# A change to a kernel

A Trainium2 kernel in raw Bass. Each change is traced through the code before it is run; then its result is given, and at the end why.

## The inputs

From the reference program:

~~~python
D_MODEL = 1024
BATCH = 1
SEQ = 256
DEPTH = 1
CONV_CH = 512
CONV_WIDTH = 31
N_HEADS = 8
HEAD_DIM = 64
ATTN_W = N_HEADS * HEAD_DIM
MOBA_BLOCK = 256
MOBA_TOPK = 3
Q_CHUNK = 128
N_EXPERTS = 32
TOP_K = 4
D_FF = D_MODEL
SWIGLU_LIMIT = 7.0
SWIGLU_ALPHA = 1.702
MOE_ROWS = 256
N_IN = 2 * CONV_CH + 3 * ATTN_W + 2 * D_MODEL
EPS = 1e-6
kernel_name = "hybrid_conformer_moba_moe_block"
_drawn_inputs = setup_inputs
def setup_inputs(seed: int = 0) -> dict:
    key = jax.random.key(seed)
    ks = jax.random.split(key, 20)
    L, D, C, A, E, F = DEPTH, D_MODEL, CONV_CH, ATTN_W, N_EXPERTS, D_FF
    n = jax.random.normal
    f32 = jnp.float32
    return {
        "x": n(ks[0], (BATCH, SEQ, D), f32),
        "norm1_g": 1.0 + 0.01 * n(ks[1], (L, D), f32),
        "w_in": n(ks[2], (L, D, N_IN), f32) * D ** -0.5,
        "b_gates": 0.01 * n(ks[3], (L, 2 * D), f32),
        "conv_dw": n(ks[4], (L, CONV_WIDTH, C), f32) * CONV_WIDTH ** -0.5,
        "conv_dw_b": 0.01 * n(ks[5], (L, C), f32),
        "conv_ln_g": 1.0 + 0.01 * n(ks[6], (L, C), f32),
        "conv_ln_b": 0.01 * n(ks[7], (L, C), f32),
        "w_conv_out": n(ks[8], (L, C, D), f32) * C ** -0.5,
        "q_norm_g": 1.0 + 0.01 * n(ks[9], (L, HEAD_DIM), f32),
        "k_norm_g": 1.0 + 0.01 * n(ks[10], (L, HEAD_DIM), f32),
        "w_attn_out": n(ks[11], (L, A, D), f32) * A ** -0.5,
        "w_out": n(ks[12], (L, D, D), f32) * D ** -0.5,
        "norm2_g": 1.0 + 0.01 * n(ks[13], (L, D), f32),
        "w_router": n(ks[14], (L, D, E), f32) * D ** -0.5,
        "b_router": 0.01 * n(ks[15], (L, E), f32),
        "w_up_gate": n(ks[16], (L, E, D, 2 * F), f32) * D ** -0.5,
        "b_up_gate": 0.01 * n(ks[17], (L, E, 2 * F), f32),
        "w_down": n(ks[18], (L, E, F, D), f32) * F ** -0.5,
        "b_down": 0.01 * n(ks[19], (L, E, D), f32),
    }
def setup_inputs(seed=0):
    import zlib
    import numpy as np
    out = dict(_drawn_inputs(seed))
    spreads = {}
    factors = {'norm1_g': 2.987,
     'b_gates': 8.0,
     'conv_dw_b': 8.72,
     'conv_ln_g': 68.217,
     'conv_ln_b': 76.35,
     'q_norm_g': 22.674,
     'k_norm_g': 8.0,
     'b_router': 10.332,
     'b_up_gate': 25.768,
     'b_down': 95.153,
     'norm2_g': 12.052}
    for name, (base, spread) in spreads.items():
        noise = np.random.default_rng([zlib.crc32(name.encode()), seed]).standard_normal(out[name].shape)
        drawn = base * np.exp(spread * noise) if base else spread * noise
        out[name] = __import__('jax').numpy.asarray(drawn.astype(out[name].dtype))
    for name, factor in factors.items():
        out[name] = (out[name] * factor).astype(out[name].dtype)
    return out
~~~

## The kernel

This version passes the check below. Parts that the changes do not touch are left out, as marked.

~~~python
import concourse.bass as bass
from concourse import mybir
from contextlib import ExitStack
F32 = mybir.dt.float32
F32R = mybir.dt.float32r
I32 = mybir.dt.int32
U32 = mybir.dt.uint32
ALU = mybir.AluOpType
ACT = mybir.ActivationFunctionType
AX = mybir.AxisListType
P = 128
T = 256
MT = T // P
D = 1024
KD = D // P
CC = 512
KC = CC // P
TAPS = 31
WARM = 13
HEADS = 8
HD = 64
E = 32
TOPK = 4
FF = 1024
# ... lines 25 to 31 left out
ITEMS = TOPK * T // SLOTS + E
# ... lines 33 to 37 left out
UPS = 2
DOWNS = 1
# ... lines 40 to 44 left out
def hybrid_block(nc, x, norm1_g, w_in, b_gates, conv_dw, conv_dw_b, conv_ln_g, conv_ln_b, w_conv_out,
                 q_norm_g, k_norm_g, w_attn_out, w_out, norm2_g, w_router, b_router,
                 w_up_gate, b_up_gate, w_down, b_down, out):
    ctx = ExitStack()
    with ctx:
# ... lines 50 to 56 left out
        UP_EVEN, EVEN_AT = sb_placed("up_even", KD * 2 * FF)
        UP_ODD, ODD_AT = sb_placed("up_odd", KD * 2 * FF)
        DOWN_EVEN, DOWN_AT = sb_placed("down_even", KD * D)
        DOWN_ODD, ODD_DOWN_AT = sb_placed("down_odd", KD * D)
        up = [r[:, :].rearrange("p (k n) -> p k n", k=KD) for r in (UP_EVEN, UP_ODD)]
        down = [r[:, :].rearrange("p (k n) -> p k n", k=KD) for r in (DOWN_EVEN, DOWN_ODD)]
        REG_U, REG_E = DOWN_ODD[:, 0:2048], DOWN_ODD[:, 4096:8192]
        E_AT = ODD_DOWN_AT + 4 * 4096
        REG_H = sb("reg_h", [P, 2048])
        REG_M = sb("reg_m", [P, 1280])
        REG_R = sb("reg_r", [P, 1152])
        slots = [REG_E, DOWN_EVEN[:, 0:4096], DOWN_EVEN[:, 4096:8192]]
# ... lines 69 to 80 left out
        ao_r = [part(n, ODD_AT, 4096 + 1024 * i, 1024)[:, :].rearrange("p (k t) -> p k t", k=KC)
                for i, n in enumerate(("ao_hi", "ao_lo"))]
        def tmp(at, n, **kw):
            v = UP_ODD[:, at:at + n]
            return v.rearrange("p (a b) -> p a b", **kw) if kw else v
        gates = tmp(0, 4096, a=16)
        xg = tmp(0, 2048, a=KD)
        squares = tmp(0, 1024)
        x_squares = tmp(2048, 1024)
        qn = tmp(2048, 1024, a=MT)
        kn = tmp(3072, 1024, a=MT)
        aT = tmp(4096, 1024, a=KC)
        cv = tmp(6144, 1024, a=KC)
        xc = tmp(7168, 1024, a=KC)
# ... lines 95 to 102 stand in the diff
        prod = REG_R[:, 0:512].rearrange("p (a b) -> p a b", a=2)
        hx = REG_H[:, :].rearrange("p (m d) -> p m d", m=MT)
        uT = REG_U.rearrange("p (k t) -> p k t", k=KD)
        mixT = uT
        def features(m):
            return hx[:, m, :].rearrange("t (f k) -> t k f", k=KD)
        def columns(t, n):
            return t.rearrange("p (f c) -> p f c", c=KD)[:, :, 4 * n:4 * n + 4]
        def u2T_half(m, b):
            return (u2T[:, 0:4, :], (u2T[:, 4:8, :], u2T_second)[m == 1 and b == 0])[m != b]
# ... lines 113 to 118 stand in the diff
        past = REG_R[0:E, 1024:1024 + ITEMS]
        ACT_A, ACT_B, ACT_C = [REG_M[:, 256 * i:256 * i + 256] for i in range(3)]
        actT = REG_R[:, 896:1152].rearrange("p (r s) -> p r s", r=KD)
        XT = REG_R[:, 0:KD * SLOTS].rearrange("p (k s) -> p k s", k=KD)
        hot = REG_R[:, 512:512 + MT * SLOTS].rearrange("p (m s) -> p m s", m=MT)
        hotg = REG_R[:, 640:896].rearrange("p (m s) -> p m s", m=MT)
        outs = UP_EVEN[:, 0:2048].rearrange("p (m d) -> p m d", m=MT)
        bdown = REG_M[0:2 * E, 768:1280]
        gT = sb("gates_t", [2 * E, T])
        wr = REG_M[:, 0:KD * E].rearrange("p (k e) -> p k e", k=KD)
        ident = sb("ident", [P, P])
        tri = REG_M[:, 768:768 + P]
        ones = REG_M[:, 896:896 + P]
# ... lines 132 to 135 left out
        dwT = REG_M[:, 256:256 + KC * TAPS].rearrange("p (c w) -> p c w", c=KC)
        epst = sb("epst", [P, 1])
        st = sb("st", [P, 24])
        ssqk = sb("ssqk", [P, 2 * MT * HEADS])
        rqk = sb("rqk", [P, 2 * MT * HEADS])
        steep = sb("steep", [P, MT * HEADS])
# ... lines 142 to 145 left out
        brt = REG_M[:, 516:516 + E]
        lg = REG_M[:, 256:256 + MT * (E + 4)].rearrange("p (m e) -> p m e", m=MT)
        kept = REG_M[:, 665:665 + MT * (E + 4)].rearrange("p (m e) -> p m e", m=MT)
        ev = REG_M[:, 380:380 + MT * E].rearrange("p (m e) -> p m e", m=MT)
        top = REG_M[:, 633:633 + 16 * MT].rearrange("p (m a j) -> p m a j", m=MT, a=2)
        gt4 = REG_M[:, 444:444 + MT * TOPK].rearrange("p (m j) -> p m j", m=MT)
        gate = sb("gate", [P, MT, E])
        msk = REG_M[:, 452:452 + MT * E].rearrange("p (m e) -> p m e", m=MT)
        pos = sb("pos", [P, MT, E])
        steps_over = REG_M[0:E, 548:548 + MAX_TILES]
        wide = REG_M[0:E, 556:556 + 1]
        key = REG_M[0:E, 557:557 + 4]
        turn = REG_M[0:E, 561:561 + 1]
        before = REG_M[0:E, 562:562 + E]
        at_turn = REG_M[0:E, 594:594 + E + 1]
        exp_col = REG_M[0:E, 630:630 + 3]
        by_turn = REG_M[0:E, 627:627 + 2]
        later = REG_M[0:E, 629:629 + 1]
        cum = sb("cum", [1, TABLE], I32)
        pick = sb("pick", [P, E])
# ... lines 166 to 171 left out
        u2T = nc.alloc_sbuf_tensor_at("u2t", [P, KD * P], F32, offset=nc.sbuf_base - 4 * KD * P)[:, :].rearrange("p (k t) -> p k t", k=KD)
        hotT = sb("hotT", [P, MT, P], F32R)
        bgc = par[:, 0:16]
        dwb, lng, lnb = par[:, 16:20], par[:, 20:24], par[:, 24:28]
        qg, kg = par[:, 28:29], par[:, 29:30]
        bank = [ctx.enter_context(nc.psum_tensor(f"bank{i}", [P, 512], F32)) for i in range(8)]
        UP, ROWS, GA, YB = bank[0:4]
        GT = ROWS[2 * E:4 * E, T:2 * T]
        def up_columns(a, k, q):
# ... lines 181 to 187 stand in the diff
        def sems(names):
            return [sem(n) for n in names.split()]
        g0_rest = sem("g0_rest")
        par_in, g1_in, small_in, bup_in, bdown_in, out_sem = sems("par_in g1_in small_in bup_in bdown_in out_sem")
        x_in = [sem(f"x_in{m}") for m in range(MT)]
        half_in = [[sem(f"half_in{s}_{b}") for b in range(2)] for s in range(2)]
        first_half_used = sem("first_half_used")
        g0_in = [sem(f"g0_in{c}") for c in range(4)]
        up_in = [[sem(f"up_in{a}_{c}") for c in range(UPS)] for a in range(2)]
        up_row = {j: sem(f"up_row{j}") for j in (0, 1, 2, 4, 5, 6)}
        first_row = [sem(f"first_row{k}") for k in range(7)]
        last_up = [sem(f"last_up{c}") for c in range(UPK)]
        last_in = [sem(f"last_in{c}") for c in range(5)]
        down_in = [[sem(f"down_in{a}_{c}") for c in range(DOWNS)] for a in range(2)]
        pool_const, expert_const = sems("pool_const expert_const")
        act_step, dve_step, pool_step = sems("act_step dve_step pool_step")
        bank_full = [sem(f"bank_full{i}") for i in range(4)]
        bank_free = [sem(f"bank_free{i}") for i in range(4)]
        ssx, rstd_ready, rstd_row, u_ready, par_full, par_ready = sems("ssx rstd_ready rstd_row u_ready par_full par_ready")
        w_hi_ready, w_lo_ready, u_hi_ready, u_lo_ready = sems("w_hi_ready w_lo_ready u_hi_ready u_lo_ready")
        mix_hi, mix_lo, cv_hi, cv_lo, o_hi = sems("mix_hi mix_lo cv_hi cv_lo o_hi")
        q_copied, qk_std, rqk_ready, qk_scaled, qkT_full, qkT_ready = sems("q_copied qk_std rqk_ready qk_scaled qkT_full qkT_ready")
        s_full, nmx_ready, exp_done, rsm_ready = sems("s_full nmx_ready exp_done rsm_ready")
# ... lines 211 to 219 stand in the diff
        xt_ready, scattered_left, scattered, hotT_full, hotT_ready = sems("xt_ready scattered_left scattered hotT_full hotT_ready")
        up_done = [sem(f"up_done{c}") for c in range(UPS)]
        down_left = sem("down_left")
        down_done = [sem(f"down_done{c}") for c in range(DOWNS)]
        clip_ready, lin_ready, sigm_ready, act_ready, actT_ready = sems("clip_ready lin_ready sigm_ready act_ready actT_ready")
        y_high, y_ready, moe_step = sems("y_high y_ready moe_step")
        out_first, out_second = sems("out_first out_second")
        block = ctx.enter_context(nc.Block())
# ... lines 228 to 291 left out
        def out_used(eng, quarter):
            if quarter < 3:
                eng.wait_ge(out_quarter, quarter + 1)
            else:
                full(eng, U_OUT + 3)
        @block.sync
        def _(sp):
            for m in range(MT):
                sp.dma_start(hx[:, m, :], x[m * P:(m + 1) * P, :]).then_inc(x_in[m], 16)
            def up_part(a, c, n):
# ... lines 302 to 311 stand in the diff
                             w_up_gate[e, :, :].rearrange("(p k) n -> p (k n)", k=KD)[:, n * first:n * end]
                             ).then_inc(up_in[a][first // UPK], 16)
            def load_down(a, first, end, e):
# ... lines 315 to 320 stand in the diff
                sp.dma_start(UP_EVEN[:, n * k + first:n * k + end],
                             w_up_gate[0, :, :].rearrange("(p k) n -> p (k n)", k=KD)[:, n * k + first:n * k + end]
                             ).then_inc(first_row[k], 16)
            def load_half(i, b):
                if i >= 3:
                    half_used(sp, i - 2, b)
                sp.dma_start(w_half(i, b)[2], half_source(i, b)).then_inc(half_in[(i - 1) % 2][b], 16)
            def load_parameters():
# ... lines 329 to 337 left out
                sp.dma_start(wr[:], w_router.rearrange("(p k) n -> p k n", k=KD)).then_inc(small_in, 16)
            first = w_whole(0)[2]
            for c in range(4):
                sp.dma_start(first[:, 2 * c:2 * c + 2, 0:256], win[:, 2 * c:2 * c + 2, 0:256]).then_inc(g0_in[c], 16)
            sp.dma_start(first[:, :, 256:512], win[:, :, 256:512]).then_inc(g0_rest, 16)
# ... lines 343 to 347 left out
            load_down(1, 1, 4, 1)
            sp.dma_start(up_part(0, 3, 4 * FF), w_up_gate[0, :, :].rearrange("(p k) n -> p (k n)", k=KD)[:, 12 * FF:16 * FF]
                         ).then_inc(first_row[6], 16)
            for i in range(3, CONV_W):
                for b in range(2):
                    load_half(i, b)
                if i in (3, 4):
                    load_up_rows(1, 3 + i, 4 + i, 1)
                if i == 5:
# ... lines 357 to 369 stand in the diff
            sp.wait_ge(cv_lo, 2)
            load_up_rows(1, 3, 4, 1)
            load_half(OUT_W + 1, 0)
            load_first_row(0)
            load_half(OUT_W + 1, 1)
            sp.wait_ge(mix_ready, 4)
            load_up_rows(1, 0, 1, 1)
            sp.wait_ge(mix_lo, 4)
            load_down(1, 0, 1, 1)
            out_used(sp, 0)
            load_down(0, 0, 1, 0)
            out_used(sp, 1)
            load_up_rows(1, 1, 2, 1)
            load_down(0, 1, 2, 0)
            out_used(sp, 2)
# ... lines 385 to 394 stand in the diff
                return sp.value_load(cum[0:1, bass.ds(t + T_FIRST, 1)], min_val=1, max_val=ITEMS - 1)
            def fetch_up(a, e, items):
                n = UPK * 2 * FF
                for c in range(UPS):
                    sp.wait_ge(up_done[c], items)
                    sp.dma_start(up_part(a, c, n), w_up_gate[bass.ds(e, 1), :, :].rearrange("e (p k) n -> p (e k n)", k=KD)[:, n * c:n * c + n]
                                 ).then_inc(up_in[a][c], 16)
            def fetch_third_up(a, items):
                n = 2 * FF
                for j, k in enumerate(FIRST_ROWS):
# ... lines 405 to 407 left out
                    first, end = (6, 8) if k == 7 else (k, k + 1)
                    sp.dma_start((UP_EVEN, UP_ODD)[a][:, n * first:n * end],
                                 w_up_gate[2, :, :].rearrange("(p k) n -> p (k n)", k=KD)[:, n * first:n * end]
                                 ).then_inc(up_in[a][k // UPK], 16)
            def fetch_down(a, e, items):
                n = DOWNK * D
                for c in range(DOWNS):
                    sp.wait_ge(down_done[c], items)
                    sp.dma_start(down_part(a, c, n), w_down[bass.ds(e, 1), :, :].rearrange("e (p r) n -> p (e r n)", r=KD)[:, n * c:n * c + n]
                                 ).then_inc(down_in[a][c], 16)
            def fetch_last_up(a, e, items):
                n = 2 * FF
                src = w_up_gate[bass.ds(e, 1), :, :].rearrange("e (p k) n -> p (e k n)", k=KD)
                sp.wait_ge(up_done[0], items)
                sp.dma_start(up_part(a, 0, UPK * n), src[:, 0:UPK * n]).then_inc(up_in[a][0], 16)
                sp.wait_ge(up_done[1], items)
                for c in range(UPK):
                    sp.dma_start(up_part(a, UPK + c, n), src[:, n * (UPK + c):n * (UPK + c + 1)]).then_inc(last_up[c], 16)
            def fetch_last_down(a, e, items):
                n = 2 * D
                sp.wait_ge(down_done[DOWNS - 1], items)
                src = w_down[bass.ds(e, 1), :, :].rearrange("e (p r) n -> p (e r n)", r=KD)
                for c in range(3):
                    sp.dma_start(down_part(a, c, n), src[:, n * c:n * c + n]).then_inc(last_in[c], 16)
                for half in range(2):
                    pair = [t.rearrange("p (r n) -> p r n", r=2)[:, :, 512 * half:512 * half + 512]
                            for t in (down_part(a, 3, n), src[:, 3 * n:4 * n])]
                    sp.dma_start(pair[0], pair[1]).then_inc(last_in[3 + half], 16)
# ... lines 436 to 444 left out
            load_down(0, 0, 4, 2)
            sp.wait_ge(cum_ready, 1)
            fetch(3, 1, fetch_down)
            with sp.Fori(2, E // 2 - 1) as pair:
                for a in range(2):
                    fetch(sp.snap(2 * pair + a), a, fetch_down)
# ... lines 451 to 457 left out
        def _(pool):
# ... lines 459 to 461 left out
            nc.gpsimd.affine_select(out=ident[:], in_=ones[:], compare_op=ALU.is_equal, fill=0.0,
                                    base=0, pattern=[[-1, P]], channel_multiplier=1).then_inc(pool_const, 1)
            nc.gpsimd.affine_select(out=tri[:], in_=ones[:], compare_op=ALU.is_gt, fill=0.0,
                                    base=0, pattern=[[1, P]], channel_multiplier=-1).then_inc(pool_const, 1)
            nc.gpsimd.iota(iota[:], [[1, T + 1]], base=0, channel_multiplier=0,
                           allow_small_or_imprecise_dtypes=True).then_inc(pool_const, 1)
# ... lines 468 to 472 left out
            nc.gpsimd.affine_select(out=dist[:, 0:P], in_=dist[:, 0:P], compare_op=ALU.is_ge, fill=FAR,
                                    base=0, pattern=[[-1, P]], channel_multiplier=1).then_inc(pool_const, 1)
            nc.gpsimd.affine_select(out=dist[:, P:3 * P], in_=dist[:, P:3 * P], compare_op=ALU.is_ge, fill=FAR,
                                    base=P, pattern=[[-1, T]], channel_multiplier=1).then_inc(pool_const, 1)
            nc.gpsimd.memset(hp, 0.0).then_inc(pool_const, 1)
            for h in range(HEADS):
                nc.gpsimd.memset(steep[:].rearrange("p (m h) -> p m h", m=MT)[:, :, h:h + 1], -2.0 ** (8.0 * (h + 1) / HEADS)).then_inc(slopes_set, 1)
# ... lines 480 to 488 left out
            for q in range(4):
                pool.wait_ge(pool_const, 6 + 2 * q)
                nc.gpsimd.tensor_copy(pick[q * E:(q + 1) * E, :], ident[0:E, 0:E]).then_inc(pool_const, 1)
                pool.wait_ge(pool_const, 7 + 2 * q)
                nc.gpsimd.memset(quarter_of[q * E:(q + 1) * E, q * SLOTS:(q + 1) * SLOTS], 1.0).then_inc(pool_const, 1)
            pool.wait_ge(pool_const, 14)
            pool.wait_ge(par_in, 16 * 8)
            pool.wait_ge(small_in, 32)
            nc.gpsimd.tensor_tensor(wr, wr, g2c[:].unsqueeze(2).to_broadcast([P, KD, E]), ALU.mult).then_inc(wr_ready, 1)
        @block.scalar
        def _(act):
# ... lines 500 to 505 left out
            act.wait_ge(pool_const, 1)
# ... lines 507 to 510 left out
            nc.scalar.activation(st[:, 2:4], st[:, 0:2], ACT.Sqrt, bias=epst[:], scale=1.0 / D).then_inc(ssx, 1)
            def weights_high(i, b):
# ... lines 513 to 519 left out
                nc.scalar.activation(hi, w, ACT.Identity).then_inc(w_hi_ready, 1)
            weights_high(0, 1)
            for half in range(2):
                act.wait_ge(u_ready, half + 1)
                ks = slice(4 * half, 4 * half + 4)
                nc.scalar.activation(u_r[0][half], uT[:, ks, :], ACT.Identity).then_inc(u_hi_ready, 1)
# ... lines 526 to 528 left out
            nc.scalar.activation(aT[:, 2:4, :], bank[(U_G + 1) % 4][:].rearrange("p (a b) -> p a b", a=2),
                                 ACT.Identity).then_inc(bank_free[(U_G + 1) % 4], 1)
# ... lines 531 to 539 left out
            for i, t in enumerate((qn, kn)):
                for m in range(MT):
                    u = U_G + 4 + 2 * i + m
                    full(act, u)
                    nc.scalar.activation(t[:, m, :], bank[u % 4][:], ACT.Identity).then_inc(q_copied, 1)
                    for h in range(HEADS):
# ... lines 546 to 553 left out
            for m in range(MT):
                u = U_G + 8 + m
                full(act, u)
                nc.scalar.activation(vv[:, m, :], bank[u % 4][:], ACT.Identity).then_inc(bank_free[u % 4], 1)
# ... lines 558 to 565 left out
            for i in range(16):
                if i == 1:
                    act.wait_ge(par_ready, 4)
                    for j in range(4):
                        t, m = divmod(j, 2)
                        act.wait_ge(qkT_full, j + 1)
                        nc.scalar.activation((qT, kT)[t][:, :, m * P:(m + 1) * P], bank[4 + j][:].rearrange("p (a b) -> p a b", a=4),
                                             ACT.Identity, scale=(qg, kg)[t]).then_inc(qkT_ready, 1)
                h = i - EXPS
                if 0 <= h < HEADS:
# ... lines 576 to 582 left out
                if 0 <= h < HEADS:
                    act.wait_ge(rsm_ready, h + 1)
                    s = sc[h % 3]
                    nc.scalar.activation(s[:, 0:P], s[:, 0:P], ACT.Identity, scale=rsm[:, h % 2, 0:1]).then_inc(p_scaled, 1)
                    nc.scalar.activation(s[:, P:3 * P], s[:, P:3 * P], ACT.Identity, scale=rsm[:, h % 2, 1:2]).then_inc(p_scaled, 1)
                h = i - EXPS - 2
                if 0 <= h < HEADS:
# ... lines 590 to 592 left out
                    nc.scalar.activation(pT[h % 2], T_BANK[:, 0:384].rearrange("p (a b) -> p a b", a=3),
                                         ACT.Identity).then_inc(t_read, 1)
                c, odd = divmod(i - EXPS - 4, 2)
                if 0 <= c < KC and not odd:
                    act.wait_ge(pv_done, 2 * c + 2)
                    nc.scalar.activation(ao_r[0][:, c, :], O_BANK[:, 0:T], ACT.Identity).then_inc(o_hi, 1)
                if i % 4 >= 2 and i < 12:
                    gate_bank(2 * (i // 4) + i % 2, ACT.Identity)
# ... lines 601 to 608 left out
            nc.scalar.activation(gates[:, 0:12, :], gates[:, 0:12, :], ACT.Sigmoid).then_inc(gates_ready, 1)
# ... lines 610 to 614 left out
            for c in range(KC):
# ... lines 616 to 618 left out
            for b in range(2):
                act.wait_ge(cT_ready, 2 * b + 2)
                nc.scalar.activation(cv_r[0][:, 2 * b:2 * b + 2, :], cv[:, 2 * b:2 * b + 2, :], ACT.Identity).then_inc(cv_hi, 1)
# ... lines 622 to 625 left out
            for b in range(4):
                act.wait_ge(mix_ready, b + 1)
# ... lines 628 to 630 left out
                nc.scalar.activation(m_r[0][b], mixT[:, 2 * b:2 * b + 2, :], ACT.Identity).then_inc(mix_hi, 1)
# ... lines 632 to 635 left out
            for m in range(MT):
                freed(act, U_OUT + m)
                step(nc.scalar.activation(squares2, columns(hx[:, m, :], 0), ACT.Square, accum_out=st[:, 22 + m:23 + m]))
            step(nc.scalar.activation(st[:, 20:22], st[:, 22:24], ACT.Identity, bias=epst[:], scale=1.0 / D))
            for m in range(MT):
                freed(act, U_OUT + 2 + m)
                step(nc.scalar.activation(squares2, columns(hx[:, m, :], 1), ACT.Square, accum_out=st[:, 12 + m:13 + m]))
                nc.scalar.activation(st[:, 14 + m:15 + m], st[:, 12 + m:13 + m], ACT.Sqrt, bias=st[:, 20 + m:21 + m], scale=1.0 / D).then_inc(std2, 1)
                if m == 0:
                    u = U_U2T + 2
# ... lines 646 to 651 stand in the diff
                nc.scalar.activation(gt4[:, m, :], top[:, m, 0, 0:TOPK], ACT.Exp, bias=st[:, 16 + m:17 + m],
                                     accum_out=st[:, 18 + m:19 + m]).then_inc(expg, 1)
            for m in range(MT):
                nc.scalar.activation(ev[:, m, :], lg[:, m, 0:E], ACT.Exp, bias=st[:, 16 + m:17 + m]).then_inc(expg, 1)
            act.wait_ge(gt_full, 1)
            nc.scalar.activation(gT[:], GT, ACT.Identity).then_inc(gt_copied, 1)
            act.wait_ge(cum_ready, 1)
            for half in range(2):
                act.dma_start(bdown[half * E:(half + 1) * E, :], b_down[:, 512 * half:512 * half + 512]).then_inc(bdown_in, 16)
            items = act.value_load(cum[0:1, E:E + 1], min_val=1, max_val=ITEMS - 1)
            with act.Fori(0, items) as n:
# ... lines 663 to 666 left out
                for half, done in enumerate((down_left, down_done[DOWNS - 1])):
                    act.wait_ge(done, n + 1)
                    r = slice(half * 64, half * 64 + 64)
                    nc.scalar.activation(ys[0:64, half, :], YB[r, :], ACT.Identity, scale=gslot[r, :]).then_inc(y_high, 1)
            for half, done in enumerate((scattered_left, scattered)):
                act.wait_ge(done, items + 1)
                nc.scalar.activation(outs[:, 0, 512 * half:512 * half + 512], acc[half][:], ACT.Identity).then_inc(out_first, 1)
# ... lines 674 to 676 left out
        def _(dve):
# ... lines 678 to 724 left out
            nc.vector.tensor_copy(dwT[:], PAR_BANK[:, 64:64 + KC * TAPS].rearrange("p (c w) -> p c w", c=KC)).then_inc(par_ready, 1)
            dve.wait_ge(par_ready, 4)
            landed = [0] * KC
            def taps(first, end, channels=range(KC)):
                for w in range(first, end):
                    for c in channels:
# ... lines 731 to 733 left out
                        else:
                            dve.wait_ge(dve_step, landed[c])
                            ins = nc.vector.scalar_tensor_tensor(cv[:, c, :], tap, dwT[:, c, w:w + 1], cv[:, c, :], ALU.mult, ALU.add)
                            if w == TAPS - 1 and c == KC - 1:
# ... lines 738 to 740 left out
            dve.wait_ge(pool_const, 6)
# ... lines 742 to 763 left out
            dve.wait_ge(slopes_set, HEADS)
            nc.vector.tensor_tensor(rqk[:, 0:MT * HEADS], rqk[:, 0:MT * HEADS], steep[:], ALU.mult).then_inc(rqk_ready, 1)
# ... lines 766 to 780 left out
            for h in range(HEADS + 1):
                if h < HEADS:
                    s = sc[h % 3]
                    slope = 2.0 ** (-8.0 * (h + 1) / HEADS)
                    dve.wait_ge(s_full, h + 1)
# ... lines 786 to 802 left out
            taps(after[HEADS + 1], TAPS - 2)
# ... lines 804 to 810 left out
            dve.wait_ge(pv_done, HEADS)
# ... lines 812 to 815 left out
            step(nc.vector.scalar_tensor_tensor(xc, MEAN_BANK[:, 0:T].unsqueeze(1).to_broadcast([P, KC, T]), -1.0 / CC, cv,
# ... lines 817 to 844 left out
            def mix_add(b):
                u = U_CONV + b
                full(dve, u)
                if b >= 1:
                    dve.wait_ge(mix_ready, b)
# ... lines 850 to 853 left out
                nc.vector.tensor_tensor(mixT[:, 2 * b:2 * b + 2, :], mixT[:, 2 * b:2 * b + 2, :], prod, ALU.add).then_inc(mix_ready, 1)
# ... lines 855 to 869 left out
            def add_to_h(n, m):
                u = U_OUT + 2 * n + m
                full(dve, u)
                hs = columns(hx[:, m, :], n)
                nc.vector.tensor_tensor(hs, hs, bank[u % 4][:].rearrange("p (f c) -> p f c", c=4), ALU.add).then_inc(bank_free[u % 4], 1)
# ... lines 875 to 883 left out
            def build_sel(e):
                nc.vector.tensor_scalar(sel[:], quarter_of[:], pick[:, e], None, ALU.mult).then_inc(sel_ready, 1)
            done(nc.vector.memset(lg[:, :, E:E + 4], -LARGEST))
            done(nc.vector.memset(top[:, :, 1, 0:4], -LARGEST))
            dve.wait_ge(pool_const, 14)
            build_sel(slice(0, 1))
            def turned_half(m, b):
                u = U_U2T + 2 * b + m
                full(dve, u)
                nc.vector.tensor_copy(u2T_half(m, b), bank[u % 4][:].rearrange("p (a b) -> p a b", a=4)).then_inc(bank_free[u % 4], 1)
            def rstd_of(m):
                dve.wait_ge(std2, m + 1)
                nc.vector.reciprocal(st[:, 6 + m:7 + m], st[:, 14 + m:15 + m]).then_inc(rstd2, 1)
# ... lines 897 to 908 stand in the diff
                step(nc.vector.scalar_tensor_tensor(lg[:, m, 0:E], LOGITS[m], st[:, 6 + m:7 + m], brt[:], ALU.mult, ALU.add))
            def largest(m):
                step(nc.vector.max(top[:, m, 0, :], lg[:, m, 0:E]))
                step(nc.vector.match_replace(kept[:, m, :], top[:, m, :, 0:4], lg[:, m, :], LARGEST))
            def choose(m):
                nc.vector.tensor_tensor(msk[:, m, :], kept[:, m, 0:E], lg[:, m, 0:E], ALU.not_equal).then_inc(tab_ready, 1)
            def place_tokens(m):
# ... lines 916 to 932 left out
            dve.wait_ge(counts_full, 1)
# ... lines 934 to 936 left out
            nc.vector.tensor_scalar(steps_over[:, 1:MAX_TILES], slot_starts, COUNTS, None, ALU.is_lt).then_inc(counts_read, 1)
            dve.wait_ge(counts_read, 1)
# ... lines 939 to 1012 left out
            for half, done in enumerate((scattered_left, scattered)):
                dve.wait_ge(done, items + 1)
                nc.vector.tensor_copy(outs[:, 1, 512 * half:512 * half + 512], acc[2 + half][:]).then_inc(out_second, 1)
        @block.tensor
        def _(pe):
# ... lines 1018 to 1026 left out
            for j in range(WARM):
                mm(acc[j % 4][:, 0:T], hotT[:, 0, :], hotT[:].rearrange("p m t -> p (m t)"), start=True, stop=True)
            pe.wait_ge(pool_const, 1)
# ... lines 1030 to 1095 left out
            for c in range(KC):
# ... lines 1097 to 1099 left out
            def half_products(o, lhs, rhs, b, clear, ks=range(KD // 2)):
                for k in ks:
                    for i, (x, y) in enumerate(((0, 0), (0, 1), (1, 0))):
                        ins = mm(o, lhs(x, k), rhs(y, k), start=(clear and k == 0 and i == 0),
                                 stop=(b == 1 and k == KD // 2 - 1 and i == 2), skip_group_check=True)
# ... lines 1105 to 1119 left out
            def channel_group(i, after):
                for b in range(2):
                    split(i, b)
                    w = w_half(i, b)
                    for c in range(KC):
# ... lines 1125 to 1131 left out
                        elif b == 0 and c == KC - 1:
# ... lines 1133 to 1135 left out
            def out_product(j, n, m, ks=range(2)):
                w = w_half(OUT_W + j // 2, j % 2)
                u = U_OUT + 2 * n + m
                if j == 0:
                    claim(u)
                for k in ks:
                    for i, (x, y) in enumerate(((0, 0), (0, 1), (1, 0))):
                        ins = mm(bank[u % 4][:], m_r[x][j][:, k, m * P:(m + 1) * P], columns(w[y][:, k, :], n),
                                 start=(j == 0 and k == 0 and i == 0), stop=(j == 3 and k == 1 and i == 2), skip_group_check=True)
                if j == 3 and ks[-1] == 1:
                    ins.then_inc(bank_full[u % 4], 1)
                return ins
# ... lines 1148 to 1152 left out
            def scores(c):
                pair = [head(h) for h in (2 * c, 2 * c + 1)]
# ... lines 1155 to 1158 left out
                for i, (r, _) in enumerate(pair):
                    mm(S_BANKS[i][:, 0:P], qT[r, c, 0:P], kT[r, c, 0:P], start=True, stop=True)
                for i, (r, _) in enumerate(pair):
                    mm(S_BANKS[i][:, P:3 * P], qT[r, c, P:T], kT[r, c, :], start=True, stop=True).then_inc(s_full, 1)
# ... lines 1163 to 1169 left out
            def attend(c):
                pair = [head(h)[0] for h in (2 * c, 2 * c + 1)]
# ... lines 1172 to 1175 left out
                for i, r in enumerate(pair):
                    mm(O_BANK[r, 0:P], v[i][0], pT[i][:, 0, :], start=True, stop=True)
                for i, r in enumerate(pair):
                    mm(O_BANK[r, P:T], v[i][0], pT[i][:, 1, :], start=True, stop=False)
                for i, r in enumerate(pair):
                    mm(O_BANK[r, P:T], v[i][1], pT[i][:, 2, :], start=False, stop=True).then_inc(pv_done, 1)
            def qk_transposes():
                pe.wait_ge(qk_scaled, 2)
                for j in range(4):
                    i, m = divmod(j, 2)
                    for c in range(KC):
                        ins = nc.tensor.transpose(bank[4 + j][:, c * P:(c + 1) * P], (qn, kn)[i][:, m, c * P:(c + 1) * P], ident[:])
                    ins.then_inc(qkT_full, 1)
            def between(i):
# ... lines 1190 to 1192 left out
                if 0 <= c < KC and not odd:
                    scores(c)
                if 0 <= i - SCORES - 3 < HEADS:
                    transposed_probs(i - SCORES - 3)
                c, odd = divmod(i - SCORES - 5, 2)
                if 0 <= c < KC and not odd:
# ... lines 1199 to 1204 left out
            def branch(i, base, src, b, before=None, after=None):
# ... lines 1206 to 1210 left out
                for c in range(2):
                    ch = 2 * (b % 2) + c
                    ins = product3(bank[u % 4][:, c * T:(c + 1) * T], lambda a, k: w[a][:, k, ch * P:(ch + 1) * P],
                                   lambda a, k: src[a][:, k, :], KC, before=before if c == 0 else None)
# ... lines 1215 to 1218 left out
            def conv_mean():
                pe.wait_ge(nmx_ready, 2 * HEADS)
# ... lines 1221 to 1233 left out
            pe.wait_ge(o_read, KC)
# ... lines 1235 to 1240 left out
            for j in range(3):
                split(OUT_W + j // 2, j % 2)
                pe.wait_ge(mix_lo, j + 1)
                for n in range(2):
                    for m in range(MT):
                        ins = out_product(j, n, m)
                ins.then_inc(out_quarter, 1)
            def transpose_h(m, b):
                u = U_U2T + 2 * b + m
                claim(u)
# ... lines 1251 to 1278 stand in the diff
                        before(m)
                    for q in range(REP):
                        ins = mm(o[q * SLOTS:(q + 1) * SLOTS, 0:256], hot[:, m, :], hx[:, m, 256 * q:256 * q + 256],
                                 start=(m == 0), stop=(m == MT - 1))
                ins.then_inc(gathered, 1)
            def bias(n):
                pe.wait_ge(sel_ready, n + 1)
                mm(UP[:], sel[:], bup[:], start=True, stop=False, skip_group_check=True)
# ... lines 1287 to 1293 stand in the diff
            claim(U_TAB + 1)
            mm(bank[(U_TAB + 1) % 4][:, 0:E], ones[:], msk[:, 0, :], start=True, stop=False)
            pe.wait_ge(tab_ready, MT)
            mm(bank[(U_TAB + 1) % 4][:, 0:E], tri[:], msk[:, 1, :], start=False, stop=True).then_inc(bank_full[(U_TAB + 1) % 4], 1)
            claim(U_WIDE)
            mm(COUNTS, msk[:, 0, :], ones[:, 0:1], start=True, stop=False)
            mm(COUNTS, msk[:, 1, :], ones[:, 0:1], start=False, stop=True).then_inc(counts_full, 1)
            freed(pe, U_TAB)
            gather(GA, lambda m: pe.wait_ge(hot_built, m + 1))
            clear(1)
            pe.wait_ge(wide_ready, 1)
            pe.wait_ge(counts_read, 1)
            mm(bank[U_WIDE % 4][0:E, 0:1], tri[0:E, 0:E], wide[:], start=True, stop=True).then_inc(bank_full[U_WIDE % 4], 1)
            clear(2)
            clear(3)
# ... lines 1309 to 1338 left out
                gates_turned(0)
                gates_turned(1).then_inc(gt_full, 1)
            table_steps = {0: rank_experts, 1: order_experts, 2: add_tiles, 3: list_tiles, 4: turn_gates}
            def scatter(n):
                for half, done in enumerate((scattered_left, scattered)):
                    pe.wait_ge(y_ready, 2 * n + 1 + half)
                    for m in range(MT):
# ... lines 1346 to 1352 stand in the diff
                    pe.wait_ge(lin_ready, n)
                    bias(n)
                pe.wait_ge(xt_ready, n + 1)
                for j, k in enumerate(FIRST_ROWS if first else range(KD)):
# ... lines 1357 to 1363 stand in the diff
                        ins = mm(UP[q * SLOTS:(q + 1) * SLOTS, :], XT[:, k, :], up_columns(a, k, q),
                                 start=False, stop=(j == KD - 1), skip_group_check=True)
                    if j % UPK == UPK - 1:
                        ins.then_inc(up_done[j // UPK], 1)
                    elif first and j in up_row:
                        ins.then_inc(up_row[j], 1)
                    if first and j in table_steps:
# ... lines 1371 to 1379 left out
                if first:
                    pe.wait_ge(gt_copied, 1)
                gather(ROWS)
                def next_bias():
                    pe.wait_ge(clip_ready, n + 1)
                    pe.wait_ge(lin_ready, n + 1)
                    bias(n + 1)
                if not last:
# ... lines 1388 to 1394 stand in the diff
                        pe.wait_ge(last_in[r // 2 + (half if r == KD - 2 else 0)], 16)
                    row = (2 * half + r % 2) * SLOTS
                    ins = mm(YB[row:row + SLOTS, :], actT[:, r, :], down[a][:, r, half * 512:(half + 1) * 512],
                             start=(r < 2), stop=(r >= KD - 2), skip_group_check=True)
                    if (r, half) == (KD - 1, 0):
                        ins.then_inc(down_left, 1)
                ins.then_inc(down_done[DOWNS - 1], 1)
            def tiles_of(e, a, pair, last=False):
                first = pe.value_load(cum[0:1, bass.ds(e, 1)], min_val=0, max_val=ITEMS - 1)
                end = pe.value_load(cum[0:1, bass.ds(e + 1, 1)], min_val=1, max_val=ITEMS - 1)
                with pe.Fori(first, end) as n:
                    tile(n, a, pair, last=last)
            end = pe.alloc_register("first_end")
            with pe.Fori(0, end) as n:
                tile(n, 0, 0, first=True)
                pe.wait_ge(cum_ready, 1)
                pe.reg_load(end, cum[0:1, 1:2])
            tiles_of(1, 1, 0)
            for j in range(4):
                mm(acc[j][:], ident[:], hx[:, j // 2, j % 2 * 512:(j % 2 + 1) * 512], start=False, stop=False, skip_group_check=True)
            pe.wait_ge(bdown_in, 32)
            for m in range(MT):
                for half in range(2):
                    r = slice(half * E, half * E + E)
                    mm(acc[2 * m + half][:], gT[r, m * P:(m + 1) * P], bdown[r, :], start=False, stop=False, skip_group_check=True)
            with pe.Fori(1, E // 2 - 1) as pair:
                for a in range(2):
                    tiles_of(pe.snap(2 * pair + a), a, pair)
# ... lines 1423 to 1427 left out
_INS = ["x", "norm1_g", "w_in", "b_gates", "conv_dw", "conv_dw_b", "conv_ln_g", "conv_ln_b", "w_conv_out",
        "q_norm_g", "k_norm_g", "w_attn_out", "w_out", "norm2_g", "w_router", "b_router",
        "w_up_gate", "b_up_gate", "w_down", "b_down"]
def kernel(**inputs):
# ... lines 1432 to 1441 left out
    result = nc.dram_tensor("out_0", (T, D), F32, kind="ExternalOutput").ap()
    hybrid_block(nc, *args, result)
    r = run_bass_kernel_spmd(nc, [arrays], core_ids=[0])
    return r.results[0]["out_0"].reshape(1, T, D)
~~~

## The check

Each version is built for the chip and then run in the instruction-level simulator with its race detector on. The run must end, and the outputs must be finite and agree with the reference within bounds. A version can fail by a data race, a semaphore race, a deadlock, NaN or inf, wrong values, a read of memory that it has not written, or a refusal by the build. The simulator fills memory that was never written with NaN and refuses most reads of bytes that still belong to an earlier tile. The race detector takes semaphore waits and drains, with what follows from them, as order. Queue order serves between TensorE's matmuls and transposes, except in the row-tile case below; on another engine it does not order a compute instruction's write after an earlier compute instruction's read, whatever the distance. It also counts as data races, when nothing orders them, two engines on one PSUM bank and 32-partition quadrant, reads included; two matmuls from different row tiles of one tiling mode into one bank and quadrant; and two Pool instructions in which different Q7 cores both read or both write the same 16 partitions, the cores being counted from each operand's start partition. A wait on an engine's compute instruction covers its earlier compute instructions. Most reads of SBUF or PSUM bytes last written under another tensor's name are refused, padding included.

## Change 1, to the kernel above

~~~diff
--- before.py
+++ after.py
@@ -95,8 +95,8 @@
         pT = [tmp(7168 + 384 * i, 384, a=3) for i in range(2)]
         hp = tmp(8192, KC * (T + TAPS - 1), a=KC)
         dist = tmp(9344, 384)
-        qT = tmp(9728, 1024, a=KC)
-        kT = tmp(10752, 1024, a=KC)
+        qT = tmp(10240, 1024, a=KC)
+        kT = tmp(11264, 1024, a=KC)
         vv = REG_U[:, 1024:2048].rearrange("p (a b) -> p a b", a=MT)
         sq = REG_U[:, 0:1024].rearrange("p (a b) -> p a b", a=KC)
         rstd_c = csum = REG_M[:, 1024:1280]
@@ -113,6 +113,7 @@
         rows = REG_R[0:30, 512:640]
         dwr = REG_R[0:TAPS, 0:512]
         sc = [REG_R[:, 384 * i:384 * i + 384] for i in range(3)]
+        parts = REG_M[:, 1024:1280].rearrange("p (m t) -> p m t", m=MT)
         squares2 = REG_R[:, 576:1088].rearrange("p (f c) -> p f c", c=4)
         u2T_second = REG_R[:, 0:512].rearrange("p (k t) -> p k t", k=4)
         trow = REG_R[0:1, 1088:1088 + ITEMS]
@@ -181,7 +182,8 @@
             return up[a][:, k, :].rearrange("p (g f) -> p g f", g=2)[:, :, 256 * q:256 * q + 256]
         S_BANKS, T_BANK, O_BANK = bank[4:6], bank[6], bank[7]
         PAR_BANK, RSTD_BANK = bank[4:6]
-        LOGITS = [b[:, 0:E] for b in bank[6:8]]
+        PARTS = [b[:, 0:P] for b in bank[6:8]]
+        LOGITS = [b[:, P:P + E] for b in bank[6:8]]
         COUNTS = ROWS[0:E, 2 * E:2 * E + 1]
         MEAN_BANK, VAR_BANK = bank[4:6]
         acc = bank[4:8]
@@ -211,9 +213,9 @@
         p_scaled, t_full, t_read, pv_done, o_read = sems("p_scaled t_full t_read pv_done o_read")
         a_ready, cv_done, csum_ready, norm_ready, cT_ready = sems("a_ready cv_done csum_ready norm_ready cT_ready")
         slopes_set, mean_full, var_full, conv_std, conv_rstd, rstd_full = sems("slopes_set mean_full var_full conv_std conv_rstd rstd_full")
-        gates_ready, mix_ready, out_quarter = sems("gates_ready mix_ready out_quarter")
+        gates_ready, mix_ready, out_quarter, out_eighth = sems("gates_ready mix_ready out_quarter out_eighth")
         wr_ready, std2, rstd2, v0_ready, expg, tab_ready = sems("wr_ready std2 rstd2 v0_ready expg tab_ready")
-        logits_full, counts_full, counts_read = sems("logits_full counts_full counts_read")
+        parts_full, parts_copied, logits_full, counts_full, counts_read = sems("parts_full parts_copied logits_full counts_full counts_read")
         gate_ready, wide_ready, cum_ready = sems("gate_ready wide_ready cum_ready")
         gt_full, gt_copied, turn_copied, lead_ready, order_ready = sems("gt_full gt_copied turn_copied lead_ready order_ready")
         hot_built, rest_built, sel_ready, gathered, rows_turned = sems("hot_built rest_built sel_ready gathered rows_turned")
@@ -302,10 +304,6 @@
                 return (UP_EVEN, UP_ODD)[a][:, n * c:n * c + n]
             def down_part(a, c, n):
                 return (DOWN_EVEN, DOWN_ODD)[a][:, n * c:n * c + n]
-            def load_up(a, c, e):
-                n = 4 * FF
-                sp.dma_start(up_part(a, c, n), w_up_gate[e, :, :].rearrange("(p k) n -> p (k n)", k=KD)[:, n * c:n * c + n]
-                             ).then_inc(up_in[a][c // 2], 16)
             def load_up_rows(a, first, end, e):
                 n = 2 * FF
                 sp.dma_start((UP_EVEN, UP_ODD)[a][:, n * first:n * end],
@@ -315,6 +313,10 @@
                 n = 2 * D
                 sp.dma_start((DOWN_EVEN, DOWN_ODD)[a][:, n * first:n * end],
                              w_down[e, :, :].rearrange("(p r) n -> p (r n)", r=KD)[:, n * first:n * end]
+                             ).then_inc(down_in[a][0], 16)
+            def load_down_columns(a, first, end, e):
+                sp.dma_start((DOWN_EVEN, DOWN_ODD)[a][:, first:end],
+                             w_down[e, :, :].rearrange("(p r) n -> p (r n)", r=KD)[:, first:end]
                              ).then_inc(down_in[a][0], 16)
             def load_first_row(k, first=0, end=2 * FF):
                 n = 2 * FF
@@ -357,13 +359,15 @@
                     for q in range(4):
                         sp.dma_start(bup[q * E:(q + 1) * E, :].rearrange("e (g f) -> e g f", g=2),
                                      b_up_gate.rearrange("e (g h f) -> e g h f", g=2, h=4)[:, :, q, :]).then_inc(bup_in, 16)
+            sp.wait_ge(s_full, HEADS)
+            load_up_rows(1, 5, 6, 1)
             load_half(CONV_W, 0)
             load_first_row(4)
             load_half(CONV_W, 1)
             load_first_row(1)
             sp.wait_ge(pv_done, HEADS)
             sp.wait_ge(cv_done, 1)
-            load_up(1, 2, 1)
+            load_up_rows(1, 4, 5, 1)
             for b in range(2):
                 load_half(OUT_W, b)
             load_up_rows(1, 2, 3, 1)
@@ -385,10 +389,13 @@
             load_first_row(3)
             load_down(0, 2, 3, 0)
             load_first_row(5, 0, FF)
+            sp.wait_ge(out_eighth, 1)
+            load_first_row(2, 0, FF)
+            load_down_columns(0, 6 * D, 7 * D, 0)
             out_used(sp, 3)
+            load_first_row(2, FF, 2 * FF)
             load_first_row(5, FF, 2 * FF)
-            load_first_row(2)
-            load_down(0, 3, 4, 0)
+            load_down_columns(0, 7 * D, 8 * D, 0)
             def expert_of(t):
                 return sp.value_load(cum[0:1, bass.ds(t + T_ORDER, 1)], min_val=0, max_val=E - 1)
             def items_before(t):
@@ -646,6 +653,9 @@
                     full(act, u)
                     nc.scalar.activation(u2T_half(0, 1), bank[u % 4][:].rearrange("p (a b) -> p a b", a=4),
                                          ACT.Identity).then_inc(bank_free[u % 4], 1)
+            act.wait_ge(parts_full, 2)
+            act.wait_ge(parts_copied, 1)
+            nc.scalar.activation(parts[:, 1, :], PARTS[1], ACT.Identity).then_inc(parts_copied, 1)
             nc.scalar.activation(mx[:, 0, 0:1], epst[:], ACT.Exp)
             act.wait_ge(v0_ready, 1)
             for m in range(MT):
@@ -897,12 +907,14 @@
                 dve.wait_ge(rstd2, m + 1)
             add_to_h(0, 0)
             add_to_h(0, 1)
+            add_to_h(1, 0)
             turned_half(0, 0)
-            add_to_h(1, 0)
+            add_to_h(1, 1)
             turned_half(1, 0)
-            add_to_h(1, 1)
+            turned_half(1, 1)
             rstd_of(0)
-            turned_half(1, 1)
+            dve.wait_ge(parts_full, 1)
+            nc.vector.tensor_copy(parts[:, 0, :], PARTS[0]).then_inc(parts_copied, 1)
             dve.wait_ge(small_in, 32)
             def biased(m):
                 dve.wait_ge(logits_full, m + 1)
@@ -1251,28 +1263,40 @@
                 for j in range(4):
                     ins = nc.tensor.transpose(bank[u % 4][:, j * P:(j + 1) * P], features(m)[:, 4 * b + j, :], ident[:])
                 ins.then_inc(bank_full[u % 4], 1)
-            def logits(m, b):
+            def logit_parts(m, b):
                 freed(pe, U_U2T + 2 * b + m)
                 for j in range(4):
-                    ins = mm(LOGITS[m], u2T_half(m, b)[:, j, :], wr[:, 4 * b + j, :], start=(b == 0 and j == 0), stop=(b == 1 and j == 3))
+                    ins = mm(PARTS[m][j * E:(j + 1) * E, :], wr[:, 4 * b + j, :], u2T_half(m, b)[:, j, :],
+                             start=(b == 0), stop=(b == 1), skip_group_check=True)
                 return ins
+            def add_parts(m):
+                pe.wait_ge(parts_copied, m + 1)
+                mm(LOGITS[m], parts[:, m, :], pick[:], start=True, stop=True).then_inc(logits_full, 1)
             def clear(j):
                 mm(acc[j][:, 0:T], hotT[:, 0, :], hotT[:].rearrange("p m t -> p (m t)"), start=True, stop=False, skip_group_check=True)
             split(OUT_W + 1, 1)
             pe.wait_ge(mix_lo, 4)
-            out_product(3, 0, 0)
-            out_product(3, 0, 1)
+            for n in range(2):
+                for m in range(MT):
+                    ins = out_product(3, n, m, (0,))
+            ins.then_inc(out_eighth, 1)
+            out_product(3, 0, 0, (1,))
+            out_product(3, 0, 1, (1,))
+            out_product(3, 1, 0, (1,))
             transpose_h(0, 0)
-            out_product(3, 1, 0)
+            out_product(3, 1, 1, (1,))
             transpose_h(1, 0)
-            out_product(3, 1, 1)
             transpose_h(0, 1)
+            transpose_h(1, 1)
             pe.wait_ge(wr_ready, 1)
-            logits(0, 0)
-            transpose_h(1, 1)
-            logits(0, 1).then_inc(logits_full, 1)
-            logits(1, 0)
-            logits(1, 1).then_inc(logits_full, 1)
+            logit_parts(0, 0)
+            logit_parts(0, 1).then_inc(parts_full, 1)
+            logit_parts(1, 0)
+            pe.wait_ge(pool_const, 14)
+            add_parts(0)
+            logit_parts(1, 1).then_inc(parts_full, 1)
+            clear(0)
+            add_parts(1)
             def gather(o, before=None):
                 for m in range(MT):
                     if before:
@@ -1287,7 +1311,6 @@
             freed(pe, U_U2T + 2)
             pe.wait_ge(bup_in, 64)
             bias(0)
-            clear(0)
             pe.wait_ge(tab_ready, 1)
             claim(U_TAB)
             mm(bank[U_TAB % 4][:, 0:E], tri[:], msk[:, 0, :], start=True, stop=True).then_inc(bank_full[U_TAB % 4], 1)
@@ -1346,7 +1369,7 @@
                         ins = mm(acc[2 * m + half][:], hotT[:, m, :], ys[:, half, :], start=False, stop=False, skip_group_check=True)
                     ins.then_inc(done, 1)
             def up_landed(a, c, pair):
-                return 16 * pair + ((48, 32), (64, 48))[a][c]
+                return 16 * pair + ((48, 32), (64, 64))[a][c]
             def tile(n, a, pair, first=False, last=False):
                 if last:
                     pe.wait_ge(clip_ready, n)
@@ -1357,7 +1380,7 @@
                     if last and k >= UPK:
                         pe.wait_ge(last_up[k - UPK], 16)
                     elif first and k < 7:
-                        pe.wait_ge(first_row[k], 32 if k == 5 else 16)
+                        pe.wait_ge(first_row[k], 32 if k in (2, 5) else 16)
                     elif not first and k % UPK == 0:
                         pe.wait_ge(up_in[a][k // UPK], up_landed(a, k // UPK, pair))
                     for q in range(REP):
@@ -1388,7 +1411,7 @@
                     next_bias()
                 pe.wait_ge(actT_ready, n + 1)
                 if not last:
-                    pe.wait_ge(down_in[a][0], 16 * pair + (32 if a == 1 else 64))
+                    pe.wait_ge(down_in[a][0], 16 * pair + (32 if a == 1 else 80))
                 order = [(r, half) for r in range(KD - 2) for half in range(2)] + [(r, half) for half in range(2) for r in (KD - 2, KD - 1)]
                 for r, half in order:
                     if last and r % 2 == 0 and (half == 0 or r == KD - 2):
~~~

### Trace

1. Hunks in diff order.
 - `qT`, `kT` move to `UP_ODD` 10240:11264 and 11264:12288.
 - New `parts` = `REG_M` 1024:1280, viewed 2×128.
 - New `PARTS` = banks 6 and 7, columns 0:128. `LOGITS` moves to columns 128:160.
 - New semaphores `out_eighth`, `parts_full`, `parts_copied`.
 - `load_up` is removed and `load_down_columns` is added.
 - SP waits `s_full` 8, loads row 5, and later loads row 4 instead of the rows 4-5 pair.
 - The SP tail waits `out_eighth`, and row 2 and down rows 6 and 7 load in pieces.
 - ACT copies `parts[:, 1]`; DVE copies `parts[:, 0]` and reorders `add_to_h` and `turned_half`.
 - PE gets `logit_parts` and `add_parts`, a split `out_product(3, ...)`, reordered transposes and an earlier `clear(0)`.
 - Wait counts change: `up_landed` 64, `first_row[2]` 32, `down_in[0]` 80.

2. `qT` and `kT`. An expert row is 2048 words, so row 5 is 10240:12288, exactly both tensors. `hp` is 8192 + 4·286 = 9336 and `dist` is 9344:9728, both in row 4. Does the row 5 DMA overtake a reader? The printed readers are the score matmuls, and `scores(c)` increments `s_full` twice for c = 0..3, giving 8. A wait on the last one covers the earlier matmuls. Row 4 still waits `pv_done` and `cv_done`. Tensors placed by lines 69-80 are left out, so words 11776:12288 cannot be checked beyond the printed views.

3. Can SP's wait on `s_full` 8 hang? The left-out loop offsets hide the exact slot. SP has by then issued every half below `CONV_W`, and a wait on `pv_done` 8, which needs all the scores, already follows soon after. No printed line makes scores depend on a `CONV_W` load.

4. Counts for experts 0 and 1.
 - `up_in[1][0]`: rows 3, 2, 0, 1 give 64.
 - `up_in[1][1]`: rows 6, 7 (at i = 3, 4), row 5 and row 4 give 64, matching the new `(64, 64)`. The old 48 was rows 6, 7 and one pair load, so no other `load_up` call is implied.
 - `first_row[2]` gets two DMAs, 32.
 - `down_in[0]` gets rows 0, 1, 2, 6D:7D, 7D:8D. Here `load_down(0, 2, 3, 0)` uses n = 2D, so rows 0-5 come in three DMAs and rows 6 and 7 in two: 80. At pair 1, `load_down(0, 0, 4, 2)` adds 16 and the wait is 16 + 80 = 96. All agree.

5. `out_eighth`. PE runs `out_product(3, n, m, (0,))` for four (n, m) and increments on the last, so every k = 0 product is complete. The second pass with `(1,)` carries stop and `bank_full`, because `ks[-1] == 1`. No bank is restarted, since start needs j == 0. The bytes of `w_half` are in left-out lines. Half of row 2 and down row 6 before, the other halves after `out_used(sp, 3)`, is consistent with k = 0 and k = 1 pieces, but cannot be proved.

6. `logit_parts` arithmetic. `wr[:, 4b+j, :]` is [128, 32] and `u2T_half(m, b)[:, j, :]` is [128, 128], so the output is [32, 128] at partitions 32j. Does start for one j wipe another's bits? The Trainium skill's PSUM page makes a zero region the bank times the written quadrants, so each j clears only its own. b = 1 then accumulates. `add_parts` multiplies [128, 128] by `pick`, four stacked 32-identities, giving the four-way sum as [tokens, 32]. `pick` is covered by `pool_const` 14. Values close.

7. `parts_copied`. DVE waits `parts_full` 1, copies, and raises it to 1. ACT waits `parts_copied` 1 before its own copy, so the value 2 can only mean both. PE waits 1 and then 2. DVE reads bank 6 while PE writes bank 7; `add_parts(0)` writes bank 6 only after the copy. ACT reads bank 7 while PE clears bank 4, and `add_parts(1)` waits 2. No bank conflict here. `bdown`, overlapping `parts`, is loaded after `cum_ready`, well after the logits.

8. Transpose claims. `transpose_h(m, 0)` needs `add_to_h(0, m)` and `transpose_h(m, 1)` needs `add_to_h(1, m)`. PE: out(3,0,0), out(3,0,1), out(3,1,0), T(0,0), out(3,1,1), T(1,0), T(0,1), T(1,1). DVE: add(0,0), add(0,1), add(1,0), turned(0,0), add(1,1), turned(1,0), turned(1,1). ACT takes turned(0,1). Each DVE wait names PE work whose own claims are met by earlier DVE entries, so there is no cycle.

9. Where do the turned halves land? `(u2T[:, 0:4, :], (u2T[:, 4:8, :], u2T_second)[m == 1 and b == 0])[m != b]`:
 - (0,0): index 0, `u2T[:, 0:4]`
 - (0,1): `u2T[:, 4:8]`
 - (1,0): `u2T_second`
 - (1,1): index 0, `u2T[:, 0:4]` again.
 So the (1,1) copy overwrites the (0,0) copy. What holds it until PE has read (0,0)?

10. Before the change, PE ran `logits(0, 0)` and then `transpose_h(1, 1)`. `turned_half(1, 1)` waits on the `bank_full` of that transpose, which covered the earlier reads. Now PE runs `transpose_h(0, 1)`, `transpose_h(1, 1)`, `pe.wait_ge(wr_ready, 1)`, `logit_parts(0, 0)`. The `bank_full` increment for unit U_U2T+3 is attached to a transpose ahead of `logit_parts(0, 0)`, so it says nothing of those matmuls.

11. Does another DVE wait cover it? Between `turned_half(0, 0)` and `turned_half(1, 1)` stand `add_to_h(1, 1)` (U_OUT+3 full) and `turned_half(1, 0)` (U_U2T+1 full), both satisfied by PE instructions before `transpose_h(1, 1)`. `rstd_of(0)` and the `parts_full` wait come after the write. In the other direction, `logit_parts(0, 0)` waits `freed(pe, U_U2T + 0)`, the bank of the (0,0) copy, and does not wait for the (1,1) copy. DVE's write of `u2T[:, 0:4, :]` and PE's reads `u2T_half(0, 0)[:, j, :]` are therefore unordered both ways. Even with favourable timing no semaphore separates them. If DVE wins, token block 0 gets block 1's second-half features as its first half.

12. `clear(0)` writes bank 4, whose last printed reader is DVE's use of `MEAN_BANK` ahead of the mixing; PE has waited `mix_lo` 4. That closes.

13. Weighing. Counts, arithmetic and the PSUM handshakes hold, and no cycle or build refusal shows. The buffer reuse in steps 9 to 11 lacks order on every schedule, and the race detector should meet it before output values are compared. The forecast is a data race on `u2T[:, 0:4, :]` between `turned_half(1, 1)` and `logit_parts(0, 0)`.

Verdict before the run: it fails with a data race (chance of passing: 3 in 100).

### Result

The version failed with a data race.

~~~text
RaceCondition: Single-core race (core 0)
WRITE(u2t_68) without proper synchronization with prior op READ(u2t_68) which is PE instruction #1114, but this WRITE is only synchronized with PE instructions through #1113.
Prior Instruction I-2840 :  PE Matmult wait:S[bank_free2]>=9 out=[dt.float32@bank6_set:[[512, 32], [1, 128]]] in=[dt.float32@u2t_68_set:[[1024, 128], [1, 128]], dt.float32@reg_m_set:[[1280, 128], [1, 32]]] start_tensor_calc=True stop_tensor_calc=False tile_size=(128, 32) tile_position=(0, 0) 
Current Instruction I-1350 : DVE TensorCopy wait:S[bank_full1]>=10 out=[dt.float32@u2t_68_set:[[1024, 128], [1, 512]]] in=[dt.float32@bank1_set:[[512, 128], [1, 512]]]  update:S[bank_free1]++1
~~~

## Trying a fix

Steps 9 to 11 found it: PE #1114, waiting on bank_free2 at least 9, is the first matmul of `logit_parts(0, 0)`; DVE I-1350 is `turned_half(1, 1)`, whose bank_full1 at least 10 covers PE only through #1113, the last transpose of `transpose_h(1, 1)`.

~~~diff
--- before.py
+++ after.py
@@ -1288,7 +1288,7 @@
             transpose_h(1, 0)
             transpose_h(0, 1)
-            transpose_h(1, 1)
             pe.wait_ge(wr_ready, 1)
             logit_parts(0, 0)
+            transpose_h(1, 1)
             logit_parts(0, 1).then_inc(parts_full, 1)
             logit_parts(1, 0)
~~~

The bank 1 increment now follows all reads of `u2T_half(0, 0)`, so DVE's wait covers them. `logit_parts(0, 0)` needs only `turned_half(0, 0)` and `wr_ready`, neither of which needs `transpose_h(1, 1)`: no cycle. Increment counts per bank stay. The remaining risk is a hidden second fault, likely in the early loads over row 5, row 2 or down row 6, whose earlier readers stand partly in left-out lines; the printed halves agree, so passing is likely. Chance of passing: 86 in 100.

The patched version passed the check.

The patched version passes, so the race is gone and no second fault showed in the simulator; it was not run on a chip. The patch cures the fault by restoring the order the passing kernel had. It gives up issuing `transpose_h(1, 1)` ahead of the `wr_ready` wait and `logit_parts(0, 0)`, and keeps the rest of the change. An increment on `logit_parts(0, 0)`, awaited by DVE before `turned_half(1, 1)`, would be another place to mend; no run tested it.

## Why change 1 failed

The check's rule decides: a write must be ordered after another engine's earlier read by semaphore waits or drains, and a wait on an engine's instruction covers only the instructions up to its increment. Before the change, `logits(0, 0)` stood ahead of `transpose_h(1, 1)`, so one increment covered both. A chip would be exposed too: the Trainium skill's architecture overview calls unsynchronised access to the same memory a real hazard. Wrong values from it were not run.

The trace in hindsight. The forecast was right, and steps 9 to 11 decided it: the index of `u2T_half`, the lost PE order and the missing DVE wait. Step 3 rested on left-out loop offsets, step 5 on left-out `w_half` bytes, and step 2 left words 11776:12288 open. The failing run settles step 3's: it reached `logit_parts(0, 0)`, which stands behind products on `OUT_W` halves that SP loads after its wait on `s_full` 8. The patched version passes with the same row 5 load, `out_eighth`, wait counts and `parts` handshake, so in the simulator those doubts close.

To carry over. When a PE transpose is moved ahead of matmuls, evaluate the destination of the copy that its semaphore releases. Check that the increment still comes after every matmul that must read the earlier contents of those bytes, or that another wait orders the copy after those matmuls.
